# A change to a kernel

A Trainium2 kernel in raw Bass. Each change is traced through the code before it is run; then its result is given, and at the end why.

## The inputs

From the reference program:

~~~python
D_MODEL = 1024
BATCH = 1
SEQ = 256
DEPTH = 2
GRID_W = 64
N_META = 16
HEAD_DIM = 64
N_Q_HEADS = D_MODEL // HEAD_DIM
N_KV_HEADS = 4
GROUP = N_Q_HEADS // N_KV_HEADS
QKV_WIDTH = (N_Q_HEADS + 2 * N_KV_HEADS) * HEAD_DIM
Q_BLOCK = 128
ROPE_AXIS = HEAD_DIM // 2
ROPE_THETA = 10000.0
D_RNN = D_MODEL
N_RG_BLOCKS = 4
RG_BW = D_RNN // N_RG_BLOCKS
CONV_W = 4
CONV_LEFT = 2
RG_C = 8.0
D_FF = 2816
N_ATTN = (DEPTH + 1) // 2
N_REC = DEPTH // 2
NORM_EPS = 1e-6
kernel_name = "hybrid_gqa_rglru_macaron_encoder"
_drawn_inputs = setup_inputs
def setup_inputs(seed: int = 0) -> dict:
    key = jax.random.key(seed)
    ks = jax.random.split(key, 20)
    nrm = lambda k, shape, fan_in: jax.random.normal(k, shape, jnp.float32) * (fan_in ** -0.5)
    a0 = jax.random.uniform(ks[14], (N_REC, 2, D_RNN), jnp.float32, 0.9, 0.999)
    return {
        "x": jax.random.normal(ks[0], (BATCH, SEQ, D_MODEL), jnp.float32),
        "meta_tokens": jax.random.normal(ks[1], (N_META, D_MODEL), jnp.float32),
        "norm_gains": 1.0 + 0.05 * jax.random.normal(ks[2], (DEPTH, 6, D_MODEL), jnp.float32),
        "ffn_w_in": nrm(ks[3], (DEPTH, 2, D_MODEL, 2 * D_FF), D_MODEL),
        "ffn_w_out": nrm(ks[4], (DEPTH, 2, D_FF, D_MODEL), D_FF),
        "attn_w_qkv": nrm(ks[5], (N_ATTN, D_MODEL, QKV_WIDTH), D_MODEL),
        "attn_q_gain": 1.0 + 0.05 * jax.random.normal(ks[6], (N_ATTN, HEAD_DIM), jnp.float32),
        "attn_k_gain": 1.0 + 0.05 * jax.random.normal(ks[7], (N_ATTN, HEAD_DIM), jnp.float32),
        "attn_w_o": nrm(ks[8], (N_ATTN, N_Q_HEADS * HEAD_DIM, D_MODEL), N_Q_HEADS * HEAD_DIM),
        "rec_w_in": nrm(ks[9], (N_REC, D_MODEL, 2 * D_RNN), D_MODEL),
        "rec_conv_w": nrm(ks[10], (N_REC, CONV_W, D_RNN), CONV_W),
        "rec_conv_b": 0.01 * jax.random.normal(ks[11], (N_REC, D_RNN), jnp.float32),
        "rec_gate_w": nrm(ks[12], (N_REC, 2, 2, N_RG_BLOCKS, RG_BW, RG_BW), RG_BW),
        "rec_gate_b": 0.01 * jax.random.normal(ks[13], (N_REC, 2, 2, D_RNN), jnp.float32),
        "rec_lambda": jnp.log(a0) - jnp.log1p(-a0),
        "rec_w_out": nrm(ks[15], (N_REC, D_RNN, D_MODEL), D_RNN),
    }
def setup_inputs(seed=0):
    import zlib
    import numpy as np
    out = dict(_drawn_inputs(seed))
    spreads = {}
    factors = {'rec_conv_b': 4.296, 'rec_gate_b': 34.252}
    for name, (base, spread) in spreads.items():
        noise = np.random.default_rng([zlib.crc32(name.encode()), seed]).standard_normal(out[name].shape)
        drawn = base * np.exp(spread * noise) if base else spread * noise
        out[name] = __import__('jax').numpy.asarray(drawn.astype(out[name].dtype))
    for name, factor in factors.items():
        out[name] = (out[name] * factor).astype(out[name].dtype)
    return out
~~~

## The kernel

This version passes the check below. Parts that the changes do not touch are left out, as marked.

~~~python
from contextlib import ExitStack
import numpy as np
import concourse.bass as bass
from concourse import mybir
ALU = mybir.AluOpType
ACT = mybir.ActivationFunctionType
F32 = mybir.dt.float32
F32R = mybir.dt.float32r
AX_X = mybir.AxisListType.X
P = 128
D = 1024
KC = D // P
SEQ = 256
META = 16
L = SEQ + META
FF = 2816
FC = FF // P
HD = 64
NKV = 4
# ... lines 20 to 28 left out
EPS = 1e-6
WEIGHT_SLOTS = 4
UNIT_TILES = 16
OUT_K = (6, 6, 5, 5)
TOK = [(0, P), (P, P), (2 * P, L - 2 * P)]
KT = 96
KTOK = [0, KT, L - KT]
OVERLAP = 2 * KT - KTOK[2]
FFN_IN_UNITS = FC
FFN_OUT_UNITS = 4 * len(OUT_K)
FFN_UNITS = FFN_IN_UNITS + FFN_OUT_UNITS
U_QKV = FFN_UNITS
U_WO = U_QKV + 6
U_FFN = [0, U_WO + 4, U_WO + 4 + FFN_UNITS, 0]
U_REC = U_FFN[2] + FFN_UNITS
# ... lines 44 to 50 stand in the diff
C_ID, C_ONES, C_BONES, C_ROT, C_COS, C_SIN = 0, P, P + 1, P + 3, 2 * P + 3, 2 * P + 3 + L
C_N = 2 * P + 3 + 2 * L
NPROJ = 6
TILES_S = 9
def shape_constants():
    c = np.zeros((P, C_N), np.float32)
    c[:, C_ID:C_ID + P] = np.eye(P)
    half = HD // 2
    for m in range(P):
        if m % HD < half:
# ... lines 61 to 77 left out
def build(nc, x, meta, gains, ffn_in, ffn_out, w_qkv, q_gain, k_gain, w_o, rec_in, conv_w, conv_b,
          gate_w, gate_b, lam, rec_out, consts, out):
    ctx = ExitStack()
    with ctx:
        def sb(name, shape, dt=F32):
            return ctx.enter_context(nc.sbuf_tensor(name, shape, dt))
        def sem(name):
            return ctx.enter_context(nc.semaphore(name))
        h = sb("h", [P, KC, L])
        xh, xl = sb("xh", [P, KC, L], F32R), sb("xl", [P, KC, L], F32R)
        raw = sb("raw", [P, WEIGHT_SLOTS, UNIT_TILES * P])
        wh = sb("wh", [P, WEIGHT_SLOTS, UNIT_TILES * P], F32R)
        wl = sb("wl", [P, WEIGHT_SLOTS, UNIT_TILES * P], F32R)
        mg = sb("mg", [P, KC, L])
        cst = sb("cst", [P, C_N])
        vec_a = sb("vec_a", [P, 96])
        vec_h = sb("vec_h", [P, 96])
        vec_b = sb("vec_b", [P, VB])
        tmp = sb("tmp", [P, 8, L])
        pad = sb("pad", [P, 2, L + 4])
        sqb = sb("sqb", [P, 2, L])
        sqh = sb("sqh", [P, 2, L])
        acc = sb("acc", [P, L])
        hacc = sb("hacc", [P, L])
        r = sb("r", [P, L])
# ... lines 103 to 108 stand in the diff
        c4 = sb("c4", [P, 2, KC])
        c8 = sb("c8", [P, 2, KC])
        qg = sb("qg", [P, 2])
        nmax = sb("nmax", [P, NKV * TILES_S])
        rsum = sb("rsum", [P, NKV * TILES_S])
        rinv = sb("rinv", [P, NKV * TILES_S])
# ... lines 115 to 122 stand in the diff
            pass
        with nc.sbuf_tensor("xch", [P, 2, 2, L], F32R) as xch, nc.sbuf_tensor("xcl", [P, 2, 2, L], F32R) as xcl, \
                nc.sbuf_tensor("xc", [P, 2, 2, L], F32) as xc, nc.sbuf_tensor("gr", [P, 2, 2, 2, L], F32) as gr, \
                nc.sbuf_tensor("gi", [P, 2, 2, 2, L], F32) as gi, nc.sbuf_tensor("gw", [P, 2, 2, 2, L], F32) as gw, \
                nc.sbuf_tensor("gm", [P, 2, 2, 2, L], F32) as gm:
            pass
        ctx.enter_context(nc.sbuf_tensor("region", [P, 2 * FC * L], F32))
        bank = [ctx.enter_context(nc.psum_tensor(f"bank{i}", [P, 512], F32)) for i in range(8)]
# ... lines 131 to 133 left out
        S_BANK = (bank[0], bank[1], bank[6], bank[7])
        ident = cst[:, C_ID:C_ID + P]
        rotm = cst[:, C_ROT:C_ROT + P]
        head_mean_w = cst[:, C_BONES:C_BONES + 2]
        mean_w = cst[:, C_ONES:C_ONES + 1]
        cos = cst[:, C_COS:C_COS + L]
        sin = cst[:, C_SIN:C_SIN + L]
# ... lines 141 to 146 stand in the diff
        s_xin = sem("tokens_landed")
        landed = [sem(f"landed{i}") for i in range(WEIGHT_SLOTS)]
        wh_ready, w_ready, out_unit_used = sem("wh_ready"), sem("w_ready"), sem("out_unit_used")
        vecs_t, x_trans = sem("vecs_transposed"), sem("x_transposed")
        lam_a, lam_v = sem("lambda_act"), sem("lambda_dve")
        h_ready, xh_ready, x_ready = sem("h_ready"), sem("xh_ready"), sem("x_ready")
        hsq_ready, hacc_step, pre_sum, pre_root, rc_ready, r_spread, r_ready = (sem(n) for n in (
            "hsq_ready", "hacc_step", "pre_sum", "pre_root", "rc_ready", "r_spread", "r_ready"))
        gu_done, gate_scaled, silu_done, up_scaled, a_full, ah_ready, a_ready = (sem(n) for n in (
            "gu_done", "gate_scaled", "silu_done", "up_scaled", "a_full", "ah_ready", "a_ready"))
        proj_done, sq_ready, mg_ready, acc_step, post_sum, post_root, rt_ready, rt_spread, mg_scaled = (sem(n) for n in (
            "proj_done", "sq_ready", "mg_ready", "acc_step", "post_sum", "post_root", "rt_ready", "rt_spread", "mg_scaled"))
        qk_done, q_squared, q_gained, q_sum, q_step, q_root, q_rot, q_cos, q_sin, q_roped, q_spread, q_final = (sem(n) for n in (
            "qk_done", "q_squared", "q_gained", "q_sum", "q_step", "q_root", "q_rot", "q_cos", "q_sin", "q_roped", "q_spread", "q_final"))
        v_done, rsq_ready, v_ready, k_dup = (sem(n) for n in ("v_done", "rsq_ready", "v_ready", "k_dup"))
        s_done, nmax_ready, p_exp, p_inv, p_norm, t_done, pt_ready, pv_done, oh_ready, o_ready = (sem(n) for n in (
            "s_done", "nmax_ready", "p_exp", "p_inv", "p_norm", "t_done", "pt_ready", "pv_done", "oh_ready", "o_ready"))
        xr_done, pad_zero, xr_scaled, conv_step, xch_ready, xcl_ready = (sem(n) for n in (
            "xr_done", "pad_zero", "xr_scaled", "conv_step", "xch_ready", "xcl_ready"))
        g_done, sig_done, exp_done, tanh_done, rec_step, root_done, ix_done, b_done, scan_done, ysum_done = (sem(n) for n in (
# ... lines 167 to 174 stand in the diff
        for u in range(UNITS):
            gates = U_REC <= u < U_ROUT and REC_ORDER[u - U_REC][0] == "g"
            count[u % WEIGHT_SLOTS] += 64 if gates else 16
            landed_at.append(count[u % WEIGHT_SLOTS])
        def slot(u):
            return u % WEIGHT_SLOTS
        def y_part(high, c):
            if c < 4:
                return (xch if high else xcl)[:, c // 2, c % 2, :]
            return (xh if high else xl)[:, c, :]
        FFN_OF_PROJ = {0: 0, 2: 1, 3: 2, 5: 3}
        X_OF_FFN = (0, 2, 3, 5)
        PRE_GAIN = [(0, 0), (0, 2), (0, 4), (1, 0), (1, 2), (1, 4)]
        POST_GAIN = [(0, 1), (0, 3), (0, 5), (1, 1), (1, 3), (1, 5)]
        PROJ_BANKS = {n: ((4, 5), (0, 1), (0, 1), (2, 3)) if n in FFN_OF_PROJ else ((0, 1), (2, 3), (4, 5), (0, 1)) for n in range(NPROJ)}
# ... lines 190 to 195 stand in the diff
            if t == 0:
                return pt[:, j % 2, :, :, 2 * P:L], src.rearrange("p (c g q) -> p c g q", c=3, g=GROUP)[:, :, :, 16:32]
            g, half = divmod(t - 1, 2)
            return pt[:, j % 2, :, g, P * half:P * half + P], src.rearrange("p (c q) -> p c q", c=3)
# ... lines 200 to 206 left out
        def _(sp):
            def load(u, it, kn, src):
                if u >= WEIGHT_SLOTS:
                    sp.wait_ge(w_ready, u - WEIGHT_SLOTS + 1 + WEIGHT_SLOTS * it)
                dst = raw[:, slot(u), 0:kn * 256].rearrange("p (k c) -> p k c", k=kn)
                sp.dma_start(dst, src).then_inc(landed[slot(u)], 16)
            def ffn(n):
                u0 = U_FFN[n]
                vin = ffn_in[n // 2, n % 2].rearrange("(k p) c -> p k c", p=P)
                vout = ffn_out[n // 2, n % 2].rearrange("(k p) c -> p k c", p=P)
                def pair(u, it, col):
                    load(u, it, KC, vin[:, :, bass.ds(col, 256)])
                    load(u + 1, it, KC, vin[:, :, bass.ds(col + FF, 256)])
                pair(u0, 0, 0)
                pair(u0 + 2, 0, 256)
                if n == 0:
                    vectors()
                with sp.Fori(0, 4) as it:
# ... lines 225 to 235 stand in the diff
                sp.dma_start(vrow[V_GATEB:V_LAM, 1, :], gate_b.rearrange("d g (c p) -> (d g c) p", p=P)).then_inc(s_vec, 16)
                sp.dma_start(vrow[V_LAM:V_QG, 1, :], lam.rearrange("d (c p) -> (d c) p", p=P)).then_inc(s_vec, 16)
                for row, gain in ((V_QG, q_gain), (V_KG, k_gain)):
                    sp.dma_start(vrow[row:row + 1, 1, :].rearrange("a (n p) -> a n p", n=2),
                                 gain.rearrange("(a b p) -> a b p", a=1, b=1).broadcast_to([1, 2, HD])).then_inc(s_vec, 16)
                sp.dma_start(cst[:, C_ROT:C_N], consts[:, C_ROT:C_N]).then_inc(s_rope, 16)
            sp.dma_start(tok_in[META:P, 0, :], x[0:P - META, :]).then_inc(s_xin, 16)
            sp.dma_start(tok_in[:, 1, :], x[P - META:2 * P - META, :]).then_inc(s_xin, 16)
            sp.dma_start(vrow[:, 0, :], gains.rearrange("l i (c p) -> (l i c) p", p=P)).then_inc(s_in, 16)
# ... lines 245 to 254 left out
            for j, what in enumerate(REC_ORDER):
                n, u = int(what[1]), U_REC + j
                if what[0] == "g":
                    sp.wait_ge(w_ready, u - WEIGHT_SLOTS + 1)
                    dst = raw[:, slot(u), :].rearrange("p (g k c) -> p g k c", g=4, k=2)
                    for g in range(4):
                        sp.dma_start(dst[:, g], gate_w[g // 2, g % 2, n].rearrange("(k p) c -> p k c", p=P)).then_inc(landed[slot(u)], 16)
                else:
                    c0 = (D if what[0] == "x" else 0) + 256 * n
                    load(u, 0, KC, v[:, :, c0:c0 + 256])
            v = rec_out.rearrange("(k p) c -> p k c", p=P)
# ... lines 266 to 276 stand in the diff
            def product(dst, u, tile, mh, ml, first, last):
                a = wh[:, slot(u), tile * P:(tile + 1) * P]
                b = wl[:, slot(u), tile * P:(tile + 1) * P]
                pe.matmul(dst, b, mh, start=first, stop=False)
                pe.matmul(dst, a, ml, start=False, stop=False)
                return pe.matmul(dst, a, mh, start=False, stop=last)
            def keep_warm(products, dst):
                for _ in range(products):
                    pe.matmul(dst[:, 0:P], ident, ident, start=True, stop=True)
# ... lines 286 to 309 left out
            def ffn(n):
                u0, f0, x0, t0, pj = U_FFN[n], n * FC, X_OF_FFN[n] * KC, FFN_T0[n], X_OF_FFN[n]
                tiles = [[(bank[ffn_banks(m)[part]][:, t0:L], u0 + part, m) for m in range(2)] for part in range(2)]
                for step in ([tiles[0] + tiles[1]] if n else tiles):
                    pe.wait_ge(w_ready, step[-1][1] + 1)
# ... lines 315 to 319 left out
                if n == 0:
                    pe.wait_ge(s_vec, 16 * 6)
                    pe.transpose(bank[6][:, 0:VB], vrow[0:VB, 1, :], ident[0:VB, 0:VB]).then_inc(vecs_t, 1)
                def mtile(u, it, m, banks, f, before):
                    if before is not None:
                        pe.wait_ge(up_scaled, before + 1 + WEIGHT_SLOTS * it)
                    for part in range(2):
                        if m == 0:
                            pe.wait_ge(w_ready, u + 1 + part + WEIGHT_SLOTS * it)
                        for k in range(KC):
                            last = product(bank[banks[part]][:, t0:L], u + part, 2 * k + m,
                                           xh[:, k, t0:L], xl[:, k, t0:L], k == 0, k == KC - 1)
                            if f == f0 + 2 and part == 0 and k == 3:
                                spread_r(X_OF_FFN[n])
                    last.then_inc(gu_done, 1)
                def pair(p, it):
                    for j in range(2):
                        m = 2 * p + j
# ... lines 338 to 349 stand in the diff
                    for j, kn in enumerate(OUT_K):
                        pe.wait_ge(w_ready, v0 + 4 * g + j + 1 + WEIGHT_SLOTS * it)
                        for m in range(2):
                            if check and j == 0:
                                pe.wait_ge(mg_ready, 8 * pj + 2 * g + m - 1 + 2 * it)
                            for k in range(kn):
                                if g == 0 and m == 0:
                                    pe.wait_ge(a_ready, f0 + k0 + k + 1)
# ... lines 358 to 384 left out
            def projection(pj, u0, ready, step, part):
                t0 = PROJ_T0[pj]
                for g in range(4):
                    pe.wait_ge(w_ready, u0 + g + 1)
                    order = [(k, m) for k in range(KC) for m in range(2)] if g == 0 else [(k, m) for m in range(2) for k in range(KC)]
                    for k, m in order:
# ... lines 391 to 395 left out
                            pe.wait_ge(ready, k // step + 1)
                        last = product(bank[PROJ_BANKS[pj][g][m]][:, t0:L], u0 + g, 2 * k + m,
                                       part(True, k)[:, t0:L], part(False, k)[:, t0:L], k == 0, k == KC - 1)
# ... lines 399 to 404 stand in the diff
                    pe.wait_ge(x_ready, KC + k + 1)
                    for m in range(KT_N):
                        last = product(bank[m][:, 0:L], U_QKV, 2 * k + m, xh[:, k, :], xl[:, k, :], k == 0, k == KC - 1)
                        if k == KC - 1:
                            last.then_inc(qk_done, 1)
                    for c, a in enumerate(KTOK):
                        dst = bank[2 + c][0:KT, 0:NKV * HD]
                        wv_h = wh[:, slot(U_QKV + 1), k * 256:(k + 1) * 256]
                        wv_l = wl[:, slot(U_QKV + 1), k * 256:(k + 1) * 256]
# ... lines 414 to 436 left out
                for t in range(KT_N, QKT):
                    if t % 2 == 0:
                        pe.wait_ge(w_ready, U_QKV + 2 + (t - KT_N) // 2 + 1)
# ... lines 440 to 452 left out
                def scores(a):
                    j, t = divmod(a, TILES_S)
                    dst = S_BANK[a % 4]
# ... lines 456 to 463 left out
                    else:
                        g, half = divmod(t - 1, 2)
# ... lines 466 to 478 left out
                def weigh(j, g):
                    a, pair = j * TILES_S + 2 * g + 2, 2 * j + g // 2
# ... lines 481 to 514 left out
            def recurrent():
# ... lines 516 to 524 left out
                for j, what in enumerate(REC_ORDER[2:], 2):
# ... lines 526 to 528 left out
                    pe.wait_ge(w_ready, u + 1)
# ... lines 530 to 539 left out
                    else:
# ... lines 541 to 544 left out
                        for m in range(2):
# ... lines 546 to 550 left out
                            last.then_inc(xr_done if x_part else e_done, 1)
            pe.wait_ge(s_in, 16 * 2)
            pe.transpose(bank[4][:, 0:96], vrow[:, 0, :], ident[0:96, 0:96]).then_inc(vecs_t, 1)
            pe.wait_ge(s_xin, 64)
            for c in range(KC):
                if c >= 4:
                    pe.wait_ge(h_ready, c - 3)
# ... lines 558 to 565 left out
            projection(1, U_WO, o_ready, 1, lambda high, c: (xh if high else xl)[:, c, :])
            ffn(1)
            ffn(2)
            recurrent()
            pe.wait_ge(sig_done, 8 * NB)
# ... lines 571 to 583 stand in the diff
                act.wait_ge(landed[slot(u)], landed_at[u] + 16 * it)
                if freed is not None:
                    act.wait_ge(*freed)
                act.activation(wh[:, slot(u), 0:kn * 256], raw[:, slot(u), 0:kn * 256], ACT.Copy).then_inc(wh_ready, 1)
            def x_high(n, c):
                t0 = PROJ_T0[n - 1] if n else 0
                g = GAIN(*PRE_GAIN[n], c)
                act.wait_ge(h_ready, 8 * n + c + 1)
                act.activation(xh[:, c, t0:L], h[:, c, t0:L], ACT.Copy, scale=vec_a[:, g:g + 1]).then_inc(xh_ready, 1)
            def h_square(n, c):
# ... lines 594 to 596 left out
                act.activation(sqh[:, c % 2, t0:L], h[:, c, t0:L], ACT.Square).then_inc(hsq_ready, 1)
# ... lines 598 to 601 left out
            def root_of_h(n):
                act.wait_ge(pre_sum, n + 1)
                act.activation(rc_pre[:, :], SUM_PRE[0:KT, SC:SC + 3], ACT.Sqrt, bias=EPS).then_inc(pre_root, 1)
            def square_tile(pj, m, b, it=0):
# ... lines 606 to 610 left out
                act.activation(sqb[:, m % 2, t0:L], bank[b][:, t0:L], ACT.Square).then_inc(sq_ready, 1)
                if isinstance(it, int):
                    act.activation(mg[:, m, t0:L], bank[b][:, t0:L], ACT.Copy, scale=gains_of[:, g:g + 1]).then_inc(mg_ready, 1)
                else:
                    act.activation(mg[:, bass.ds(2 * it + m, 1), t0:L].rearrange("p a l -> p (a l)"), bank[b][:, t0:L],
                                   ACT.Copy, scale=gains_of[:, bass.ds(2 * it + g, 1)]).then_inc(mg_ready, 1)
            def root_of_projection(pj):
                act.wait_ge(post_sum, pj + 1)
                act.activation(rc_post[:, :], SUM_POST[0:KT, SC:SC + 3], ACT.Sqrt, bias=EPS).then_inc(post_root, 1)
            loads = [0]
            def load_table(func):
                if loads[0]:
                    act.wait_ge(table_loaded, loads[0])
                loads[0] += 1
                act.activation(warm[:, 1:2], warm[:, 0:1], func).then_inc(table_loaded, 1)
            def lambda_exponents():
# ... lines 627 to 629 left out
                act.activation(small[:, 1, :], small[:, 0, :], ACT.Exp, scale=-1.0).then_inc(lam_a, 1)
            def ffn(n, after):
                u0, f0, t0, pj = U_FFN[n], n * FC, FFN_T0[n], X_OF_FFN[n]
                def silu(m, it=0):
                    b = m % 2
                    act.wait_ge(gate_scaled, f0 + m + 1 + 4 * it)
                    if f0 + m >= 2:
                        act.wait_ge(a_full, f0 + m - 1 + 4 * it)
                    act.activation(sl[:, b, t0:L], gp[:, b, t0:L], ACT.Silu).then_inc(silu_done, 1)
                def hidden_high(m, it=0):
                    b = m % 2
                    act.wait_ge(a_full, f0 + m + 1 + 4 * it)
                    act.activation(ah[:, m, t0:L] if isinstance(it, int) else
                                   ah[:, bass.ds(4 * it + m, 1), t0:L].rearrange("p a l -> p (a l)"),
                                   aa[:, b, t0:L], ACT.Copy).then_inc(ah_ready, 1)
                def pair(p, it=0):
                    for m in (2 * p, 2 * p + 1):
                        silu(m, it)
# ... lines 648 to 654 stand in the diff
                silu(0)
                silu(1)
                high(u0 + 5, 0)
# ... lines 658 to 669 stand in the diff
                        next_unit(g, j, it, (out_unit_used, used))
                    square_tile(pj, 2 * g, PROJ_BANKS[pj][g][0], it)
                    square_tile(pj, 2 * g + 1, PROJ_BANKS[pj][g][1], it)
                    if g < 3:
                        next_unit(g, 3, it, None)
                def next_unit(g, j, it, freed):
                    if g < 3:
                        high(u0 + FFN_IN_UNITS + 4 * g + j + 4, it, OUT_K[j], freed)
                    elif after:
                        high(u0 + FFN_UNITS + j, 0, KC, freed)
                if n == 0:
                    lambda_exponents()
                load_table(ACT.Sqrt)
                group(0)
                with act.Fori(0, 2) as it:
# ... lines 685 to 690 stand in the diff
                    square_tile(pj, 2 * g + 1, PROJ_BANKS[pj][g][1])
                    if g < 3:
                        high(u0 + g + 4, 0)
                root_of_projection(pj)
            def attention():
                def squared(t):
# ... lines 697 to 699 left out
                    act.activation(qs[:, t % 2, :], bank[t % 2][:, 0:L], ACT.Square).then_inc(q_squared, 1)
# ... lines 701 to 704 left out
                    act.activation(qp[:, t % 2, :], bank[t % 2][:, 0:L], ACT.Copy, scale=qg[:, g:g + 1]).then_inc(q_gained, 1)
                def root(t):
                    act.wait_ge(q_step, 3 * t + 1)
                    v = hs[:, t].rearrange("p c g -> p (c g)")
                    act.activation(v, v, ACT.Sqrt, bias=EPS).then_inc(q_root, 1)
# ... lines 710 to 727 left out
                def exponent(a):
# ... lines 729 to 731 left out
                    act.activation(prow[:, a % 4, :], S_BANK[a % 4][:, 0:L], ACT.Exp, bias=nmax[:, a:a + 1],
                                   accum_out=rsum[:, a:a + 1]).then_inc(p_exp, 1)
                def place(a):
# ... lines 735 to 737 left out
                    dst, src = turned_tile(a)
# ... lines 739 to 755 left out
            def recurrent():
# ... lines 757 to 767 left out
                def gates(n, d):
                    for o in range(8 * n + 4 * d, 8 * n + 4 * d + 4):
# ... lines 770 to 773 left out
                        dst = (gr, gi)[g % 2][:, n % 2, d, i, :]
                        v = V_GATEB + g * KC + 2 * n + i
                        act.activation(dst, GATE_BANKS[o % 4][:, 0:L], ACT.Sigmoid, bias=vec_b[:, v:v + 1]).then_inc(sig_done, 1)
                def exponents(n, d):
                    act.wait_ge(sig_done, 8 * n + 4 * d + 4)
                    for i in range(2):
                        act.activation(gw[:, n % 2, d, i, :], gr[:, n % 2, d, i, :], ACT.Exp,
                                       scale=c8[:, d, 2 * n + i:2 * n + i + 1]).then_inc(exp_done, 1)
                def tangents(n, d):
                    act.wait_ge(exp_done, 4 * n + 2 * d + 2)
                    for i in range(2):
                        act.activation(gr[:, n % 2, d, i, :], gr[:, n % 2, d, i, :], ACT.Tanh,
                                       scale=c4[:, d, 2 * n + i:2 * n + i + 1]).then_inc(tanh_done, 1)
# ... lines 787 to 854 left out
            act.dma_start(tok_in[0:META, 0, :], meta).then_inc(s_xin, 16)
            act.dma_start(tok_in[0:L - 2 * P, 2, :], x[2 * P - META:SEQ, :]).then_inc(s_xin, 16)
# ... lines 857 to 873 left out
            high(U_WO + 3 + 4, 0)
            ffn(1, True)
            make_x(3)
            high(U_FFN[1] + FFN_UNITS + 3, 0)
            ffn(2, True)
            make_x(4)
            recurrent()
            projection(4, U_ROUT)
# ... lines 882 to 890 stand in the diff
                dve.wait_ge(wh_ready, u + 1 + WEIGHT_SLOTS * it)
                w = raw[:, slot(u), 0:kn * 256]
                dve.tensor_tensor(wl[:, slot(u), 0:kn * 256], w, wh[:, slot(u), 0:kn * 256].bitcast(F32), ALU.subtract).then_inc(w_ready, 1)
            def low_x(n, c):
                t0 = PROJ_T0[n - 1] if n else 0
                g = GAIN(*PRE_GAIN[n], c)
                dve.wait_ge(xh_ready, 8 * n + c + 1)
                dve.scalar_tensor_tensor(xl[:, c, t0:L], h[:, c, t0:L], vec_a[:, g:g + 1], xh[:, c, t0:L].bitcast(F32),
                                         ALU.mult, ALU.subtract).then_inc(x_ready, 1)
            def rc_of_h(n):
                dve.wait_ge(pre_root, n + 1)
                dve.reciprocal(rc_pre[:, :], rc_pre[:, :]).then_inc(rc_ready, 1)
# ... lines 903 to 907 left out
            def add_squares(pj, m, it=0):
# ... lines 909 to 911 left out
                dve.tensor_tensor(acc[:, t0:L], acc[:, t0:L], sqb[:, m % 2, t0:L], ALU.add).then_inc(acc_step, 1)
            def clear_sum():
                dve.memset(acc[:, :], 0.0).then_inc(acc_step, 2)
            def residual(pj):
                n, t0 = pj + 1, PROJ_T0[pj]
                dve.wait_ge(post_root, pj + 1)
                dve.reciprocal(rc_post[:, :], rc_post[:, :]).then_inc(rt_ready, 1)
                dve.wait_ge(mg_ready, 8 * pj + 8)
                dve.wait_ge(rt_spread, pj + 1)
                def scale(c):
                    dve.tensor_tensor(mg[:, c, t0:L], mg[:, c, t0:L], SUM_POST[:, t0:L], ALU.mult).then_inc(mg_scaled, 1)
# ... lines 923 to 941 stand in the diff
                if n == 0:
                    dve.wait_ge(vecs_t, 2)
                    dve.tensor_copy(vec_b[:, :], bank[6][:, 0:VB]).then_inc(vec_ready, 1)
                def scaled(m, it=0):
                    banks = ffn_banks(m)
                    b = m % 2
                    dve.wait_ge(gu_done, f0 + m + 1 + 4 * it)
                    if f0 + m >= 2:
                        dve.wait_ge(silu_done, f0 + m - 1 + 4 * it)
                    dve.tensor_tensor(gp[:, b, t0:L], bank[banks[0]][:, t0:L], r[:, t0:L], ALU.mult).then_inc(gate_scaled, 1)
                    dve.tensor_tensor(up[:, b, t0:L], bank[banks[1]][:, t0:L], r[:, t0:L], ALU.mult).then_inc(up_scaled, 1)
                def hidden(m, it=0):
                    b = m % 2
                    dve.wait_ge(silu_done, f0 + m + 1 + 4 * it)
                    dve.wait_ge(up_scaled, f0 + m + 1 + 4 * it)
                    if f0 + m >= 2:
                        dve.wait_ge(ah_ready, f0 + m - 1 + 4 * it)
                    dve.tensor_tensor(aa[:, b, t0:L], sl[:, b, t0:L], up[:, b, t0:L], ALU.mult).then_inc(a_full, 1)
                def tile_low(m, it=0):
                    b = m % 2
                    dve.wait_ge(ah_ready, f0 + m + 1 + 4 * it)
                    if isinstance(it, int):
                        d, s = al[:, m, t0:L], ah[:, m, t0:L].bitcast(F32)
                    else:
                        d = al[:, bass.ds(4 * it + m, 1), t0:L].rearrange("p a l -> p (a l)")
                        s = ah[:, bass.ds(4 * it + m, 1), t0:L].bitcast(F32).rearrange("p a l -> p (a l)")
                    dve.tensor_tensor(d, aa[:, b, t0:L], s, ALU.subtract).then_inc(a_ready, 1)
                def pair(p, it=0):
                    for j in range(2):
                        scaled(2 * p + j, it)
                        hidden(2 * p + j, it)
# ... lines 973 to 979 stand in the diff
                hidden(0)
                hidden(1)
                tile_low(0)
                tile_low(1)
                low(u0 + 5, 0)
                pair(1)
                with dve.Fori(0, 3) as it:
                    pair(2, it)
                    pair(3, it)
# ... lines 989 to 994 stand in the diff
                    elif after:
                        low(u0 + FFN_UNITS + j, 0)
                def group(g, it=0):
# ... lines 998 to 1005 left out
                    dve.wait_ge(vec_ready, 3)
                    softplus()
                with dve.Fori(0, 2) as it:
# ... lines 1009 to 1014 stand in the diff
                        add_squares(pj, 2 * g)
                        add_squares(pj, 2 * g + 1)
                        low(u0 + g + 4, 0)
                residual(pj)
            def attention():
                def head_root_in(t):
                    dve.wait_ge(q_sum, t + 1)
                    dve.tensor_tensor(hs[:, t], QSUM[0:KT, 0:6].rearrange("p (c g) -> p c g", g=2),
                                      rsq[:, :].rearrange("p (c o) -> p c o", o=1).broadcast_to([KT, 3, 2]), ALU.mult).then_inc(q_step, 1)
                def head_factor(t):
                    dve.wait_ge(q_root, t + 1)
                    dve.reciprocal(hs[:, t], hs[:, t]).then_inc(q_step, 1)
                    dve.wait_ge(q_step, 3 * t + 2)
                    dve.tensor_tensor(hs[:, t], hs[:, t], rc_pre[:, :].rearrange("p (c o) -> p c o", o=1).broadcast_to([KT, 3, 2]),
                                      ALU.mult).then_inc(q_step, 1)
                def times_sin(t):
# ... lines 1031 to 1033 left out
                    dve.tensor_tensor(pad[:, t % 2, 0:L], ROTB[:, 0:L], sin, ALU.mult).then_inc(q_sin, 1)
                def final(t):
                    dve.wait_ge(q_roped, t + 1)
                    dve.wait_ge(q_spread, t + 1)
                    if t < KT_N:
                        dve.tensor_tensor(kd[:, 2 * t, :], qn[:, t % 2, :], QSCALE[:, 0:L], ALU.mult)
                        dve.tensor_tensor(kd[:, 2 * t + 1, :], qn[:, t % 2, :], QSCALE[:, 0:L], ALU.mult).then_inc(q_final, 1)
                    else:
                        dve.tensor_tensor(qt[:, t - KT_N, :], qn[:, t % 2, :], QSCALE[:, 0:L], ALU.mult).then_inc(q_final, 1)
                rc_of_h(1)
                dve.wait_ge(rc_ready, 2)
                dve.tensor_tensor(rsq[:, :], rc_pre[:, :], rc_pre[:, :], ALU.mult).then_inc(rsq_ready, 1)
                dve.wait_ge(v_done, 1)
                for c in range(3):
                    dve.tensor_scalar(vt[:, c, :], bank[2 + c][0:KT, 0:NKV * HD], rc_pre[:, c:c + 1], None, ALU.mult).then_inc(v_ready, 1)
# ... lines 1049 to 1228 left out
            dve.memset(pad[:, :, :], 0.0).then_inc(pad_zero, 1)
            dve.wait_ge(vecs_t, 1)
            dve.tensor_copy(vec_a[:, :], bank[4][:, 0:96]).then_inc(vec_ready, 1)
            dve.tensor_scalar(vec_h[:, :], bank[4][:, 0:96], 0.5, None, ALU.mult).then_inc(vec_ready, 1)
            dve.wait_ge(vec_ready, 2)
            for c in range(KC):
                dve.wait_ge(x_trans, c + 1)
                dve.tensor_copy(h[:, c, :], bank[4 + c % 4][:, 0:L]).then_inc(h_ready, 1)
# ... lines 1237 to 1250 left out
            low(U_FFN[1] + FFN_UNITS + 3, 0)
# ... lines 1252 to 1254 left out
            dve.memset(pad[:, :, 0:CONVL], 0.0).then_inc(pad_zero, 1)
            dve.memset(pad[:, :, CONVL + L:], 0.0).then_inc(pad_zero, 1)
            recurrent()
            projection(4, U_ROUT)
# ... lines 1259 to 1267 stand in the diff
                t0 = PROJ_T0[n - 1] if n else 0
                if n:
                    pool.wait_ge(pre_sum, n)
                for c in range(KC):
# ... lines 1272 to 1274 left out
                    else:
                        pool.wait_ge(hacc_step, 8 * n + c)
                        pool.tensor_tensor(hacc[:, t0:L], hacc[:, t0:L], sqh[:, c % 2, t0:L], ALU.add).then_inc(hacc_step, 1)
            def rotary():
                def times_cos(t):
# ... lines 1280 to 1282 left out
                    pool.tensor_tensor(qc[:, t % 2, :], qp[:, t % 2, :], cos, ALU.mult).then_inc(q_cos, 1)
                def roped(t):
# ... lines 1285 to 1288 left out
                    pool.tensor_tensor(qn[:, t % 2, :], qc[:, t % 2, :], pad[:, t % 2, 0:L], ALU.add).then_inc(q_roped, 1)
                pool.wait_ge(s_rope, 16)
                times_cos(0)
                for t in range(1, QKT):
                    times_cos(t)
                    roped(t - 1)
                    if t == KT_N + 1:
                        pool.wait_ge(q_final, KT_N)
                        pool.dma_start(kd[HD:P, 0:NKV:2, :], kd[0:HD, 0:NKV:2, :]).then_inc(k_dup, 16)
                        pool.dma_start(kd[0:HD, 1:NKV:2, :], kd[HD:P, 1:NKV:2, :]).then_inc(k_dup, 16)
                roped(QKT - 1)
            def recurrent():
# ... lines 1301 to 1305 left out
                def gated_input(n):
                    for d in range(2):
                        pool.wait_ge(sig_done, 8 * n + 4 * d + 4)
                        pool.tensor_tensor(gi[:, n % 2, d], gi[:, n % 2, d], xc[:, n % 2], ALU.mult).then_inc(ix_done, 1)
# ... lines 1310 to 1314 left out
                def y_sum(n):
# ... lines 1316 to 1373 left out
~~~

## The check

Each version is built for the chip and then run in the instruction-level simulator with its race detector on. The run must end, and the outputs must be finite and agree with the reference within bounds. A version can fail by a data race, a semaphore race, a deadlock, NaN or inf, wrong values, a read of memory that it has not written, or a refusal by the build. The simulator fills memory that was never written with NaN and refuses most reads of bytes that still belong to an earlier tile.

## Change 1, to the kernel above

~~~diff
--- before.py
+++ after.py
@@ -44,7 +44,9 @@
 REC_ORDER = ["x0", "x1", "e0", "g0", "g1", "x2", "x3", "e1", "g2", "g3", "e2", "e3"]
 U_ROUT = U_REC + len(REC_ORDER)
 U_FFN[3] = U_ROUT + 4
-UNITS = U_FFN[3] + FFN_UNITS
+LAST_K = (4, 4, 4, 4, 4, 2)
+U_LAST = U_FFN[3] + FFN_IN_UNITS
+UNITS = U_LAST + 2 * len(LAST_K)
 GAIN = lambda layer, i, c: (layer * 6 + i) * KC + c
 V_CONVW, V_CONVB, V_GATEB, V_LAM, V_QG, V_KG = 0, 32, 40, 72, 88, 89
 VB = 90
@@ -103,6 +105,8 @@
         rc_pre = sb("rc_pre", [KT, 3])
         rc_post = sb("rc_post", [KT, 3])
         rsq = sb("rsq", [KT, 3])
+        ysq = sb("ysq", [P, 2, 2])
+        yrt = sb("yrt", [P, 2, 2])
         hs = sb("hs", [KT, QKT, 3, 2])
         warm = sb("warm", [1, 2])
         small = sb("small", [P, 8, 16])
@@ -115,8 +119,7 @@
         prow = sb("prow", [P, 4, L])
         with nc.sbuf_tensor("ah", [P, FC, L], F32R) as ah, nc.sbuf_tensor("al", [P, FC, L], F32R) as al:
             pass
-        with nc.sbuf_tensor("tok_in", [P, 3, D], F32) as tok_in, nc.sbuf_tensor("vrow", [96, 2, P], F32) as vrow, \
-                nc.sbuf_tensor("tok_out", [P, 2, D], F32) as tok_out:
+        with nc.sbuf_tensor("tok_in", [P, 3, D], F32) as tok_in, nc.sbuf_tensor("vrow", [96, 2, P], F32) as vrow:
             pass
         with nc.sbuf_tensor("qt", [P, QT_N, L], F32) as qt, nc.sbuf_tensor("kd", [P, NKV, L], F32) as kd, \
                 nc.sbuf_tensor("vt", [KT, 3, NKV * HD], F32) as vt, nc.sbuf_tensor("pt", [KT, 2, 3, GROUP, L], F32) as pt:
@@ -141,6 +144,9 @@
         qp, qs, qn, qc = tmp[:, 0:2, :], tmp[:, 2:4, :], tmp[:, 4:6, :], tmp[:, 6:8, :]
         gp, sl, up, aa = qp, qs, qn, qc
         ys = tmp
+        h_tok, y_tok = (v[:, :, :].rearrange("p c l -> p (c l)")[:, 0:2 * D].rearrange("p (t c) -> p t c", t=2) for v in (mg, tmp))
+        last_gain = prow[:, :, :].rearrange("p c l -> p (c l)")[:, 0:D]
+        junk = pad[:, :, :].rearrange("p c l -> p (c l)")[:, 0:D // 2]
         s_in, s_vec = sem("gains_landed"), sem("vectors_landed")
         table_loaded, warm_set = sem("table_loaded"), sem("warm_set")
         s_rope = sem("rotary_tables_landed")
@@ -167,8 +173,11 @@
             "g_done", "sig_done", "exp_done", "tanh_done", "rec_step", "root_done", "ix_done", "b_done", "scan_done", "ysum_done"))
         e_done, e_scaled, gelu_done, y_full, yh_ready, y_ready = (sem(n) for n in (
             "e_done", "e_scaled", "gelu_done", "y_full", "yh_ready", "y_ready"))
-        out_t, s_out = sem("out_transposed"), sem("out_stored")
-        out_copied = [sem("out_copied0"), sem("out_copied1")]
+        s_out, s_gain = sem("out_stored"), sem("last_gain_landed")
+        h_turned, h_turned_copied = sem("h_turned"), sem("h_turned_copied")
+        last_unit_used, y_done, y_squared, y_sum, y_root, y_gained = (sem(n) for n in (
+            "last_unit_used", "y_done", "y_squared", "y_sum", "y_root", "y_gained"))
+        y_factor, out_ready = sem("y_factor"), [sem("out_ready0"), sem("out_ready1")]
         vec_ready = sem("vec_ready")
         last_b_done = sem("last_b_done")
         landed_at, count = [], [0] * WEIGHT_SLOTS
@@ -190,6 +199,8 @@
         PROJ_T0 = [META if n >= 4 else 0 for n in range(NPROJ)]
         FFN_T0 = [0, 0, 0, META]
         ACC = 8
+        def last_bank(half, t):
+            return bank[(4, 2)[half] + t]
         def turned_tile(a):
             j, t = divmod(a, TILES_S)
             src = bank[2 + a % 2][0:KT, 0:3 * P]
@@ -225,11 +236,24 @@
                     pair(u0 + 4, it, 512 * it + 512)
                     pair(u0 + 6, it, 512 * it + 768)
                 pair(u0 + 20, 0, 2560)
+                if n == 3:
+                    last_out(vout)
+                    return
                 with sp.Fori(0, 4) as it:
                     k0 = 0
                     for j, kn in enumerate(OUT_K):
                         load(u0 + FFN_IN_UNITS + j, it, kn, vout[:, k0:k0 + kn, bass.ds(256 * it, 256)])
                         k0 += kn
+            def last_out(vout):
+                sp.wait_ge(pv_done, 2 * NKV)
+                sp.wait_ge(xr_done, KC)
+                sp.dma_start(last_gain, gains[1, 5:6, :].broadcast_to([P, D])).then_inc(s_gain, 16)
+                for half in range(2):
+                    for j, kn in enumerate(LAST_K):
+                        u = U_LAST + len(LAST_K) * half + j
+                        sp.wait_ge(w_ready, u - WEIGHT_SLOTS + 1)
+                        dst = raw[:, slot(u), 0:kn * 512].rearrange("p (k c) -> p k c", k=kn)
+                        sp.dma_start(dst, vout[:, 4 * j:4 * j + kn, 512 * half:512 * half + 512]).then_inc(landed[slot(u)], 16)
             def vectors():
                 sp.dma_start(vrow[V_CONVW:V_CONVB, 1, :], conv_w.rearrange("j (c p) -> (j c) p", p=P)).then_inc(s_vec, 16)
                 sp.dma_start(vrow[V_CONVB:V_GATEB, 1, :], conv_b.rearrange("(c p) -> c p", p=P)).then_inc(s_vec, 16)
@@ -266,11 +290,11 @@
             for j in range(4):
                 load(U_ROUT + j, 0, KC, v[:, :, 256 * j:256 * j + 256])
             ffn(3)
-            for half in range(2):
-                cols = slice(D // 2 * half, D // 2 * (half + 1))
-                for t in range(2):
-                    sp.wait_ge(out_copied[t], half + 1)
-                    sp.dma_start(out[t * P:(t + 1) * P, cols], tok_out[:, t, cols]).then_inc(s_out, 16)
+            for t in range(2):
+                for half in range(2):
+                    cols = slice(D // 2 * half, D // 2 * (half + 1))
+                    sp.wait_ge(out_ready[t], half + 1)
+                    sp.dma_start(out[t * P:(t + 1) * P, cols], h_tok[:, t, cols]).then_inc(s_out, 16)
             sp.wait_ge(s_out, 16 * 4)
         @block.tensor
         def _(pe):
@@ -338,12 +362,23 @@
                         before = {2: None, 3: f0, 4: f0 + 1}.get(m, f0 + m - 2)
                         mtile(u0 + 2 * p, it, j, ffn_banks(m), f0 + m, before)
                 pair(1, 0)
+                if n == 3:
+                    turn_h(0)
                 pair(2, 0)
+                if n == 3:
+                    turn_h(1)
                 pair(3, 0)
+                if n == 3:
+                    turn_h(2)
                 with pe.Fori(0, 3) as it:
                     pair(4, it)
                     pair(5, it)
+                if n == 3:
+                    turn_h(3)
                 pair(10, 0)
+                if n == 3:
+                    last_out(f0)
+                    return
                 v0 = u0 + FFN_IN_UNITS
                 def group(g, it, banks, check):
                     k0 = 0
@@ -399,6 +434,33 @@
                         if k == KC - 1:
                             last.then_inc(proj_done, 1)
                 mean_of_projection(pj)
+            def turn_h(i):
+                t, half = divmod(i, 2)
+                if i:
+                    pe.wait_ge(h_turned_copied, i)
+                for c in range(4):
+                    last = pe.transpose(bank[6][:, c * P:(c + 1) * P], h[:, 4 * half + c, META + t * P:META + (t + 1) * P], ident)
+                last.then_inc(h_turned, 1)
+            def last_out(f0):
+                for half in range(2):
+                    for j, kn in enumerate(LAST_K):
+                        u = U_LAST + len(LAST_K) * half + j
+                        pe.wait_ge(w_ready, u + 1)
+                        final = j == len(LAST_K) - 1
+                        for k, t in [(k, t) for t in range(2) for k in range(kn)] if final else [(k, t) for k in range(kn) for t in range(2)]:
+                            f = 4 * j + k
+                            if half == 0 and t == 0:
+                                pe.wait_ge(a_ready, f0 + f + 1)
+                            dst = last_bank(half, t)[:, :]
+                            th, tl = (v[:, f, META + t * P:META + (t + 1) * P] for v in (ah, al))
+                            h512, l512 = (v[:, slot(u), 512 * k:512 * k + 512] for v in (wh, wl))
+                            pe.matmul(dst, th, l512, start=f == 0, stop=False)
+                            pe.matmul(dst, tl, h512, start=False, stop=False)
+                            last = pe.matmul(dst, th, h512, start=False, stop=f == FC - 1)
+                            if f == FC - 1:
+                                last.then_inc(y_done, 1)
+                        if not final:
+                            last.then_inc(last_unit_used, 1)
             def attention():
                 pe.wait_ge(w_ready, U_QKV + 2)
                 for k in range(KC):
@@ -571,13 +633,6 @@
             keep_warm(14, bank[6])
             projection(4, U_ROUT, y_ready, 2, y_part)
             ffn(3)
-            for c in range(KC):
-                pe.wait_ge(h_ready, 6 * KC + c + 1)
-                for t in range(2):
-                    last = pe.transpose(bank[2 * t + c // 4][:, (c % 4) * P:(c % 4 + 1) * P],
-                                        h[:, c, META + t * P:META + (t + 1) * P], ident)
-                    if c % 4 == 3:
-                        last.then_inc(out_t, 1)
         @block.scalar
         def _(act):
             def high(u, it, kn=KC, freed=None):
@@ -648,7 +703,7 @@
                         hidden_high(m, it)
                     for j in range(2):
                         out_unit = 2 * p + j + 4 - FFN_IN_UNITS
-                        high(u0 + 2 * p + j + 4, it, OUT_K[out_unit] if out_unit >= 0 else KC)
+                        high(u0 + 2 * p + j + 4, it, OUT_K[out_unit] if out_unit >= 0 and n < 3 else KC)
                 root_of_h(X_OF_FFN[n])
                 high(u0 + 4, 0, KC, (gu_done, f0 + 2))
                 load_table(ACT.Silu)
@@ -658,12 +713,27 @@
                 hidden_high(0)
                 hidden_high(1)
                 pair(1)
-                with act.Fori(0, 3) as it:
-                    pair(2, it)
-                    pair(3, it)
+                if n == 3:
+                    copy_h(0)
+                    pair(2)
+                    copy_h(1)
+                    pair(3)
+                    copy_h(2)
+                    with act.Fori(0, 2) as it:
+                        pair(4, it)
+                        pair(5, it)
+                else:
+                    with act.Fori(0, 3) as it:
+                        pair(2, it)
+                        pair(3, it)
                 pair(8)
                 pair(9)
+                if n == 3:
+                    copy_h(3)
                 pair(10)
+                if n == 3:
+                    last_out()
+                    return
                 def group(g, it=0):
                     for j in range(3):
                         used = 12 * n + 3 * g + j + 1 + 3 * it
@@ -685,6 +755,29 @@
                     group(1, it)
                 group(3)
                 root_of_projection(pj)
+            def copy_h(i):
+                t, half = divmod(i, 2)
+                act.wait_ge(h_turned, i + 1)
+                act.activation(h_tok[:, t, 512 * half:512 * half + 512], bank[6][:, :], ACT.Copy).then_inc(h_turned_copied, 1)
+            def last_out():
+                load_table(ACT.Sqrt)
+                for i in range(5):
+                    high(U_LAST + 4 + i, 0, KC, (last_unit_used, i + 1))
+                def squares(half, t):
+                    act.wait_ge(y_done, 2 * half + t + 1)
+                    if half + t:
+                        act.wait_ge(y_squared, 2 * half + t)
+                    act.activation(junk, last_bank(half, t)[:, :], ACT.Square, accum_out=ysq[:, t, half:half + 1]).then_inc(y_squared, 1)
+                high(U_LAST + 9, 0, KC, (y_done, 2))
+                squares(0, 0)
+                squares(0, 1)
+                high(U_LAST + 10, 0, KC, (last_unit_used, 6))
+                high(U_LAST + 11, 0, 2 * LAST_K[-1], (last_unit_used, 7))
+                for t in range(2):
+                    squares(1, t)
+                    act.wait_ge(y_sum, t + 1)
+                    act.wait_ge(y_squared, 3 + t)
+                    act.activation(yrt[:, t, 1:2], ysq[:, t, 1:2], ACT.Sqrt, scale=4.0 / D, bias=yrt[:, t, 0:1]).then_inc(y_root, 1)
             def projection(pj, u0):
                 for g in range(4):
                     square_tile(pj, 2 * g, PROJ_BANKS[pj][g][0])
@@ -882,9 +975,6 @@
             make_x(5)
             high(U_ROUT + 3 + 4, 0)
             ffn(3, False)
-            for i, t in ((0, 0), (0, 1), (1, 1)):
-                act.wait_ge(out_t, 2 * i + t + 1)
-                act.activation(tok_out[:, t, 512 * i:512 * i + 512], bank[2 * t + i][:, :], ACT.Copy).then_inc(out_copied[t], 1)
         @block.vector
         def _(dve):
             def low(u, it, kn=KC):
@@ -923,19 +1013,12 @@
                 def add(c):
                     dve.wait_ge(mg_scaled, 8 * pj + c + 1)
                     dve.tensor_tensor(h[:, c, t0:L], h[:, c, t0:L], mg[:, c, t0:L], ALU.add).then_inc(h_ready, 1)
-                if n < NPROJ:
-                    for c in range(KC):
-                        scale(c)
-                        add(c)
-                        if c >= 1:
-                            low_x(n, c - 1)
-                    low_x(n, KC - 1)
-                else:
-                    scale(0)
-                    for c in range(KC):
-                        if c + 1 < KC:
-                            scale(c + 1)
-                        add(c)
+                for c in range(KC):
+                    scale(c)
+                    add(c)
+                    if c >= 1:
+                        low_x(n, c - 1)
+                low_x(n, KC - 1)
             def ffn(n, after):
                 u0, f0, t0, pj = U_FFN[n], n * FC, FFN_T0[n], X_OF_FFN[n]
                 r_of_h(X_OF_FFN[n])
@@ -973,7 +1056,7 @@
                         tile_low(2 * p + j, it)
                     for j in range(2):
                         out_unit = 2 * p + j + 4 - FFN_IN_UNITS
-                        low(u0 + 2 * p + j + 4, it, OUT_K[out_unit] if out_unit >= 0 else KC)
+                        low(u0 + 2 * p + j + 4, it, OUT_K[out_unit] if out_unit >= 0 and n < 3 else KC)
                 scaled(0)
                 scaled(1)
                 low(u0 + 4, 0)
@@ -989,6 +1072,9 @@
                 pair(8)
                 pair(9)
                 pair(10)
+                if n == 3:
+                    last_out()
+                    return
                 def next_unit(g, j, it):
                     if g < 3:
                         low(u0 + FFN_IN_UNITS + 4 * g + j + 4, it, OUT_K[j])
@@ -1009,6 +1095,31 @@
                     group(1, it)
                 group(3)
                 residual(pj)
+            def last_out():
+                def gained(half, t):
+                    cols = slice(512 * half, 512 * half + 512)
+                    dve.wait_ge(y_squared, 2 * half + t + 1)
+                    dve.wait_ge(s_gain, 16)
+                    dve.tensor_tensor(y_tok[:, t, cols], last_bank(half, t)[:, :], last_gain[:, cols], ALU.mult).then_inc(y_gained, 1)
+                for i in range(6):
+                    low(U_LAST + 4 + i, 0)
+                for t in range(2):
+                    dve.wait_ge(y_squared, t + 1)
+                    dve.tensor_scalar(yrt[:, t, 0:1], ysq[:, t, 0:1], 4.0 / D, 4.0 * EPS, ALU.mult, ALU.add).then_inc(y_sum, 1)
+                    gained(0, t)
+                low(U_LAST + 10, 0)
+                low(U_LAST + 11, 0, 2 * LAST_K[-1])
+                dve.wait_ge(h_turned_copied, 4)
+                for t in range(2):
+                    gained(1, t)
+                    dve.wait_ge(y_root, t + 1)
+                    dve.reciprocal(yrt[:, t, 1:2], yrt[:, t, 1:2]).then_inc(y_factor, 1)
+                    dve.wait_ge(y_factor, t + 1)
+                    for half in range(2):
+                        cols = slice(512 * half, 512 * half + 512)
+                        dve.wait_ge(y_gained, 2 + t + 1)
+                        dve.scalar_tensor_tensor(h_tok[:, t, cols], y_tok[:, t, cols], yrt[:, t, 1:2], h_tok[:, t, cols],
+                                                 ALU.mult, ALU.add).then_inc(out_ready[t], 1)
             def projection(pj, u0):
                 for g in range(4):
                     if g < 3:
@@ -1259,9 +1370,6 @@
             low(U_ROUT + 3 + 4, 0)
             clear_sum()
             ffn(3, False)
-            dve.wait_ge(out_t, 3)
-            dve.wait_ge(out_copied[0], 1)
-            dve.tensor_copy(tok_out[:, 0, 512:1024], bank[1][:, :]).then_inc(out_copied[0], 1)
         @block.gpsimd
         def _(pool):
             def sum_squares(n):
~~~

### Trace

1. Hunks in order.
- Units: `LAST_K`, `U_LAST` and `UNITS` give FFN 3 twelve output units of up to 4×512 columns.
- SBUF: `ysq` and `yrt` added, `tok_out` removed. Views: `h_tok` on mg, `y_tok` on tmp, `last_gain` on prow, `junk` on pad.
- Semaphores: out_t and out_copied replaced by thirteen names. `last_bank` gives banks 4, 5 (half 0) and 2, 3 (half 1).
- SP: `last_out` loads the gain and the units; stores now come from h_tok.
- PE: `turn_h` into bank 6, `last_out` with tokens as stationary operand, final transposes removed.
- ACT: `copy_h`, a re-split Fori, `last_out`, old copies removed.
- DVE: the residual's else branch removed, `last_out` added, old copy removed.

2. Space, bytes per partition. h, xh, xl, mg: 34816. raw, wh, wl: 98304. cst: 803×4 = 3212. vec_a, vec_h, vec_b: 1128. tmp 8704, pad 2208, sqb and sqh 4352, acc, hacc and r 3264, prow 4352, region 47872. That is 208212. The small tensors add about 1.4 KB, so about 209600, and the new ones add 32. The limit is about 208 KiB. The recurrent group needs 13056 + 34816 = 47872, the region's size. It fits. The views fit too: 2048 of 2176 (mg, tmp), 1024 of 1088 (prow), 512 of 552 (pad). The printed semaphore names come to a little over 100, below the 256 on the core, of which some are reserved.

3. Do units and slots line up? U_LAST = u0+22. ACT pair(9) calls high on u0+22 and u0+23, and pair(10) on u0+24 and u0+25. With `n < 3` false, kn is KC, so 2048 columns = 4×512. Then `for i in range(5)` covers +4..+8, followed by +9, +10 and +11. DVE low covers +4..+9, +10, +11. `w_ready` and `wh_ready` stay consecutive. SP waits `w_ready, u - WEIGHT_SLOTS + 1` before overwriting raw, so both readers of the old unit are done. Each load adds 16, as landed_at counts.

4. Are wh slots freed correctly? Unit +4+i replaces +i, and PE increments last_unit_used after j = 0..4, so the wait i+1 is exact. +9 replaces +5, the final unit, which gives y_done 2 after t = 1: the ACT wait is (y_done, 2). +10 replaces +6, the sixth increment; +11 replaces +7, the seventh. All match.

5. Unit +5 loads only 2×512 columns, but high copies 2048. Columns 1024:2048 still hold unit +1's data: initialised, not being written by a DMA, and PE reads only k = 0, 1. Harmless.

6. Matmul: th is [128 features, 128 tokens] at META+128t, and h512 is [128 features, 512 columns]; the output [128, 512] is one full bank. The three products are hi·lo, lo·hi, hi·hi. `start=f == 0` occurs once per bank, and the t = 0 and t = 1 groups sit in different banks, so no first_mm clears another group's bits. FFN_T0[3] = 16, so ah and al are written on 16:272, exactly the tokens read. `a_ready, f0 + f + 1` is waited at t = 0, which comes before t = 1 in both orders.

7. Are banks 2 to 5 free? Half 0 starts after the gate/up tiles. The earlier group-0 pairing uses banks 4 and 5 at this same point, and tile 2, if it used them, was scaled long before, by the up_scaled waits of later tiles. Half 1 (banks 2, 3) follows a_ready f0+22, which comes after every scaled. ACT reads bank 4 after y_done 1, DVE after y_squared 1, and PE does not return there. Half 1 is the same with y_done 3, 4 and y_squared 3, 4. No same-bank overlap.

8. Is bank 6 free for turn_h? The definition of ffn_banks is left out. In ffn(0) PE transposes the vectors into bank 6 after tiles 0 and 1 and before tile 2; DVE copies it only after r_of_h. Tile 2 has `before` None, so a tile 2 in bank 6 would destroy that data, as would an r spread there; tiles 0/1 there would themselves be overwritten by the transpose before DVE scales them. From tile 3 on the `before` values show reuse of the sets of tiles 0 and 1. So the FFN tiles avoid bank 6. If SUM_POST is bank 6, its last reads precede h_ready and x_ready of norm 5, which PE needs for tile 0.

9. turn_h against copy_h: i = 0..3 gives (t, half) = (0,0), (0,1), (1,0), (1,1) on both sides. PE waits for the i-th copy before reusing the bank. PE order: pair 1, T0, pair 2, T1, pair 3, T2, pairs 4..9, T3, pair 10. ACT: pair 1, C0, pair 2, C1, pair 3, C2, two trips of (4, 5) = pairs 4..7, 8, 9, C3, 10. Offsets at trip 1 are ah index 4+8 = 12 for pair 6, and units advance by 4. No cycle, because every C(i) needs only PE work before it.

10. Is mg free at C0? Its last readers are DVE add(c) of residual(4), each counted in h_ready, which ACT x_high and PE through x_ready have passed. h is not written again. tmp: y_tok overlays gp, sl, up and aa, but gained(0,0) waits for a square, hence y_done, hence all a_ready, which covers ACT's and DVE's reads.

11. prow and pad: SP reaches last_out after w_ready of late FFN 3 units, long after attention and recurrence. The added waits pv_done 8 and xr_done 8 must be reachable. xr_done is one per m over four x units = 8. The pv_done increments are left out; `pair = 2 * j + g // 2` runs to eight pairs, consistent with 8. junk overlays pad, whose convolution readers feed h; consecutive squares wait on y_squared.

12. The arithmetic: original ½·y·g/√(ms+eps) = y·g/√(4ms+4eps). yrt0 = 4·s0/D + 4·EPS; ACT adds 4/D·s1 and takes Sqrt. gains[1,5] matches POST_GAIN[5]. The broadcast has step 0 in the source only.

13. Same-engine dependences: DVE reciprocal waits y_root, its scalar use waits y_factor, and the last operation waits y_gained 3+t. ACT Sqrt waits y_sum and y_squared 3+t. h_turned_copied 4 is waited before h_tok is read. out_ready[t] reaches 1 then 2, SP waits half+1, and s_out ends at 64.

14. Deadlock at the tail: DVE low(+9) needs ACT high(+9), which needs y_done 2, which needs units 0..5, already lowered. ACT squares(0, t) need no DVE work. high(+10) needs PE on +6, lowered before. y_sum comes before low(+10). No cycle.

15. Removed blocks: the waits on out_t, out_copied, post_sum 6, mg_ready and the spread of projection 5 go with their producers, since all four engines return early at n == 3. residual is now called only with n ≤ 5, so the dropped branch is dead.

16. Weighing: no fault was followed to a failure. The riskiest access is turn_h's write of bank 6 between FFN tiles, closed by `pe.wait_ge(h_turned_copied, i)` and the bank argument of step 8. What remains is the unseen pv_done total and bank names. The forecast is a pass.

Verdict before the run: it passes the check (chance of passing: 85 in 100).

### Result

The version passed the check. It also gave the right result on a Trainium2 chip.

## Why change 1 passed

A near version failed with a data race:

~~~text
PsumBankConflict: PSUM bank conflict (core 0): DVE READ(bank2) and the earlier Activation READ(bank2) both use PSUM bank 2, partitions 0-31, and nothing orders them: the earlier instruction is Activation instruction #761 and engine DVE is only synchronized with Activation instructions through #760.
Prior Instruction I-9180 : ACT Activation wait:S[y_squared]>=2 out=[dt.float32@pad_set:[[552, 128], [1, 512]], dt.float32@ysq_set+1:[[4, 128], [1, 1]]] in=[dt.float32@bank2_set:[[512, 128], [1, 512]], 0, 1, 0] func=ActivationFunctionType.Square  update:S[y_squared]++1
[cut]
~~~

From that version to this one:

~~~diff
--- before.py
+++ after.py
@@ -1099,5 +1099,5 @@
                 def gained(half, t):
                     cols = slice(512 * half, 512 * half + 512)
-                    dve.wait_ge(y_done, 2 * half + t + 1)
+                    dve.wait_ge(y_squared, 2 * half + t + 1)
                     dve.wait_ge(s_gain, 16)
                     dve.tensor_tensor(y_tok[:, t, cols], last_bank(half, t)[:, :], last_gain[:, cols], ALU.mult).then_inc(y_gained, 1)
~~~

The easiest place to break is the hand-over of a finished output bank. PE fills `last_bank(half, t)`, then ACT squares it and DVE multiplies the same bank by `last_gain`. Both are reads, yet the Trainium skill's PSUM page says two engines must not use one bank and quadrant at once, reads against reads included, and the checker's message applies the same rule.

`dve.wait_ge(y_squared, 2 * half + t + 1)` in `gained` keeps it right. The ACT Square raises `y_squared` on completion, so DVE starts after ACT's read.

The near version waited for `y_done` there, which orders DVE behind PE only. Its message names a DVE READ of bank 2 and ACT instruction #761, I-9180, with DVE synchronized only through #760. That Square waits `y_squared` >= 2, reads bank 2 and writes `ysq_set+1`: it is `squares(1, 0)`, and `last_bank(1, 0)` is bank 2. The DVE reader is likely `gained(1, 0)`, which waited only for `y_done` 3.

Half 0 stayed ordered even there, because `dve.wait_ge(y_squared, t + 1)` for the `yrt` step stands just before `gained(0, t)`. Half 1 has no such neighbour, so the wait inside `gained` alone protects banks 2 and 3. The near version on a chip: not run.

The trace in hindsight. The forecast was right. Step 7 decided it: DVE reads bank 4 after `y_squared` 1, and half 1 likewise after 3 and 4, which is the order the near version loses.

Step 1 is false in one count, "replaced by thirteen names": `s_out` already existed, and the change adds twelve semaphores (`out_ready` being two).

Step 16 ranked bank 6 as the riskiest access; the near run shows that half 1's read of bank 2 hung on one wait.

Step 8 rested on the left-out `ffn_banks` and SUM_POST, and step 11 on the left-out `pv_done` increments. The checker's pass settles these doubts for the simulator; the separate chip run gave the right result.

To carry over. When a change lets ScalarE and VectorE both read a finished PSUM bank, check for each half and tile that the second reader waits on the first reader's completion, and not merely on the matmul's.
